# Start-up of the Strassen-style up-projection: earlier T/B22 preparation, later context norm, and unit 1's weight rounding moved to the scalar engine

A Trainium2 kernel in raw Bass, reviewed for correctness before it was run.

## The reference

~~~python
import math
import jax, jax.numpy as jnp
from jax import lax
import numpy as np
D_MODEL = 1024
BATCH = 1
SEQ = 256
DEPTH = 1
DEC_BATCH = 1
DEC_SEQ = 1024
PAST_LEN = 256
GRID_W = 64
EPS = 1e-6
D_HY = 512
HY_SHORT = 3
N_BANDS = 8
FILT_EMB = 1 + 2 * N_BANDS
FILT_HID = 64
DECAY_SLOW = -math.log(1e-2) / 1.5
DECAY_FAST = -math.log(1e-2) / 0.3
D_FN = 512
N_FN_GROUPS = 4
FN_GROUP = D_FN // N_FN_GROUPS
D_RG = 1024
N_RG_BLOCKS = 8
RG_BLOCK = D_RG // N_RG_BLOCKS
RG_CONV = 4
RG_C = 8.0
D_FF = -(-8 * D_MODEL // (3 * 256)) * 256
D_IN = 3 * D_HY + D_FN + 2 * D_RG + 3 * D_MODEL
SPLITS = (3 * D_HY, 3 * D_HY + D_FN, 3 * D_HY + D_FN + D_RG, 3 * D_HY + D_FN + 2 * D_RG)
kernel_name = 'hybrid_hyena_fnet_rglru_prefix_step'
def rmsnorm(x, g):
    xf = x.astype(jnp.float32)
    y = xf * lax.rsqrt(jnp.mean(xf * xf, axis=-1, keepdims=True) + EPS)
    return (y * g.astype(jnp.float32)).astype(x.dtype)
def depthwise_conv(x, w, b, pad_l, pad_r):
    L = x.shape[1]
    xp = jnp.pad(x, ((0, 0), (pad_l, pad_r), (0, 0)))
    out = b
    for k in range(w.shape[0]):
        out = out + xp[:, k:k + L] * w[k]
    return out
def hyena_filters(L, fw1, fb1, fw2, fb2, fw3, ffreq):
    f32 = jnp.float32
    t = jnp.arange(L, dtype=f32) / L
    ang = 2.0 * math.pi * t[:, None] * jnp.arange(1, N_BANDS + 1, dtype=f32)
    feats = jnp.concatenate([t[:, None], jnp.sin(ang), jnp.cos(ang)], axis=-1)
    freq = ffreq.astype(f32)
    h = jnp.sin(freq * (feats @ fw1.astype(f32) + fb1.astype(f32)))
    h = jnp.sin(freq * (h @ fw2.astype(f32) + fb2.astype(f32)))
    h = (h @ fw3.astype(f32)).reshape(L, 2, 2, D_HY)
    deltas = jnp.linspace(DECAY_SLOW, DECAY_FAST, D_HY, dtype=f32)
    h = h * jnp.exp(-t[:, None] * deltas)[:, None, None, :]
    fwd = h[:, :, 0]
    bwd = h[1:, :, 1][::-1]
    k = jnp.concatenate([fwd, jnp.zeros((1, 2, D_HY), f32), bwd], axis=0)
    k = k * lax.rsqrt(jnp.sum(k * k, axis=0, keepdims=True) + EPS)
    return jnp.fft.rfft(k, axis=0)
def fft_conv(z, kf):
    L = z.shape[1]
    zf = jnp.fft.rfft(z, n=2 * L, axis=1)
    return jnp.fft.irfft(zf * kf, n=2 * L, axis=1)[:, :L]
def hyena_branch(u, conv_w, conv_b, kf, bias):
    u = depthwise_conv(u, conv_w, conv_b, HY_SHORT // 2, HY_SHORT - 1 - HY_SHORT // 2).astype(jnp.float32)
    v, x1, x2 = jnp.split(u, 3, axis=-1)
    bias = bias.astype(jnp.float32)
    z = x1 * (fft_conv(v, kf[:, 0]) + bias[0] * v)
    z = x2 * (fft_conv(z, kf[:, 1]) + bias[1] * z)
    return z
def fnet_branch(u):
    B, L, _ = u.shape
    g = u.astype(jnp.float32).reshape(B, L, N_FN_GROUPS, FN_GROUP)
    return jnp.real(jnp.fft.fft2(g, axes=(1, 3), norm='ortho')).reshape(B, L, D_FN)
def _lin_combine(e1, e2):
    a1, b1 = e1
    a2, b2 = e2
    return a1 * a2, a2 * b1 + b2
def rglru_scan(x, w_r, b_r, w_i, b_i, lam, h0, reverse, reset):
    f32 = jnp.float32
    B, L, _ = x.shape
    xb = x.reshape(B, L, N_RG_BLOCKS, RG_BLOCK)
    r = jax.nn.sigmoid(jnp.einsum('blnc,ncd->blnd', xb, w_r.astype(f32)).reshape(B, L, D_RG) + b_r.astype(f32))
    i = jax.nn.sigmoid(jnp.einsum('blnc,ncd->blnd', xb, w_i.astype(f32)).reshape(B, L, D_RG) + b_i.astype(f32))
    log_a = -RG_C * r * jax.nn.softplus(-lam.astype(f32))
    a = jnp.exp(log_a)
    mult = jnp.sqrt(-jnp.expm1(2.0 * log_a))
    if reset:
        mult = mult.at[:, L - 1 if reverse else 0].set(1.0)
    A, Bc = lax.associative_scan(_lin_combine, (a, mult * (i * x)), axis=1, reverse=reverse)
    h = Bc + A * h0[:, None, :]
    final = h[:, 0] if reverse else h[:, -1]
    return h, final
def trunk_layer(x, mod, rg_h0, reset, lp):
    (n1, n2, w_in, hcw, hcb, fw1, fb1, fw2, fb2, fw3, ffreq, hbias, w_a, w_b,
     rcw, rcb, wr, br, wi, bi, lam, w_c, w_o, w_gu, w_down) = lp
    dt = x.dtype
    L = x.shape[1]
    sh1, sc1, g1, sh2, sc2, g2 = jnp.split(mod[:, None, :].astype(dt), 6, axis=-1)
    h = rmsnorm(x, n1) * (1 + sc1) + sh1
    u = h @ w_in
    u_hy, u_fn, u_rx, u_ry, u_g = jnp.split(u, SPLITS, axis=-1)
    kf = hyena_filters(L, fw1, fb1, fw2, fb2, fw3, ffreq)
    y_a = hyena_branch(u_hy, hcw, hcb, kf, hbias).astype(dt) @ w_a
    y_b = fnet_branch(u_fn).astype(dt) @ w_b
    xr = depthwise_conv(u_rx, rcw, rcb, RG_CONV // 2, RG_CONV - 1 - RG_CONV // 2).astype(jnp.float32)
    h_f, s_f = rglru_scan(xr, wr[0], br[0], wi[0], bi[0], lam[0], rg_h0[:, 0], False, reset)
    h_b, s_b = rglru_scan(xr, wr[1], br[1], wi[1], bi[1], lam[1], rg_h0[:, 1], True, reset)
    y_c = ((h_f + h_b).astype(dt) * jax.nn.gelu(u_ry)) @ w_c
    ga, gb, gc = jnp.split(jax.nn.sigmoid(u_g), 3, axis=-1)
    x = x + g1 * ((ga * y_a + gb * y_b + gc * y_c) @ w_o)
    h = rmsnorm(x, n2) * (1 + sc2) + sh2
    gt, up = jnp.split(h @ w_gu, 2, axis=-1)
    x = x + g2 * ((jax.nn.silu(gt) * up) @ w_down)
    return x, jnp.stack([s_f, s_b], axis=1)
def setup_inputs(seed: int = 0) -> dict:
    key = jax.random.key(seed)
    ks = iter(jax.random.split(key, 48))
    def nrm(shape, scale):
        return jax.random.normal(next(ks), shape, jnp.float32) * scale
    D = D_MODEL
    lam_u = jax.random.uniform(next(ks), (DEPTH, 2, D_RG), jnp.float32, 0.9, 0.999)
    return {
        'x_prompt': nrm((BATCH, SEQ, D), 1.0),
        'x_sample': nrm((DEC_BATCH, DEC_SEQ, D), 1.0),
        'c': nrm((DEC_BATCH, D), 1.0),
        'state_rglru': nrm((DEC_BATCH, DEPTH, 2, D_RG), 0.5),
        'c_ctx': nrm((D,), 1.0),
        'norm1_g': 1.0 + nrm((DEPTH, D), 0.02),
        'norm2_g': 1.0 + nrm((DEPTH, D), 0.02),
        'w_ada': nrm((DEPTH, D, 6 * D), 0.5 * D ** -0.5),
        'b_ada': nrm((DEPTH, 6 * D), 0.01),
        'w_in': nrm((DEPTH, D, D_IN), D ** -0.5),
        'hy_conv_w': nrm((DEPTH, HY_SHORT, 3 * D_HY), HY_SHORT ** -0.5),
        'hy_conv_b': nrm((DEPTH, 3 * D_HY), 0.01),
        'hy_f_w1': nrm((DEPTH, FILT_EMB, FILT_HID), FILT_EMB ** -0.5),
        'hy_f_b1': nrm((DEPTH, FILT_HID), 0.1),
        'hy_f_w2': nrm((DEPTH, FILT_HID, FILT_HID), FILT_HID ** -0.5),
        'hy_f_b2': nrm((DEPTH, FILT_HID), 0.1),
        'hy_f_w3': nrm((DEPTH, FILT_HID, 4 * D_HY), FILT_HID ** -0.5),
        'hy_f_freq': 1.0 + nrm((DEPTH, FILT_HID), 0.1),
        'hy_bias': nrm((DEPTH, 2, D_HY), 0.1),
        'w_a': nrm((DEPTH, D_HY, D), D_HY ** -0.5),
        'w_b': nrm((DEPTH, D_FN, D), D_FN ** -0.5),
        'rg_conv_w': nrm((DEPTH, RG_CONV, D_RG), RG_CONV ** -0.5),
        'rg_conv_b': nrm((DEPTH, D_RG), 0.01),
        'rg_wr': nrm((DEPTH, 2, N_RG_BLOCKS, RG_BLOCK, RG_BLOCK), RG_BLOCK ** -0.5),
        'rg_br': nrm((DEPTH, 2, D_RG), 0.01),
        'rg_wi': nrm((DEPTH, 2, N_RG_BLOCKS, RG_BLOCK, RG_BLOCK), RG_BLOCK ** -0.5),
        'rg_bi': nrm((DEPTH, 2, D_RG), 0.01),
        'rg_lam': jnp.log(lam_u) - jnp.log1p(-lam_u),
        'w_c': nrm((DEPTH, D_RG, D), D_RG ** -0.5),
        'w_o': nrm((DEPTH, D, D), D ** -0.5),
        'w_gu': nrm((DEPTH, D, 2 * D_FF), D ** -0.5),
        'w_down': nrm((DEPTH, D_FF, D), D_FF ** -0.5),
        'final_g': 1.0 + nrm((D,), 0.02),
    }
def reference(x_prompt, x_sample, c, state_rglru, c_ctx, norm1_g, norm2_g, w_ada, b_ada, w_in,
              hy_conv_w, hy_conv_b, hy_f_w1, hy_f_b1, hy_f_w2, hy_f_b2, hy_f_w3, hy_f_freq, hy_bias,
              w_a, w_b, rg_conv_w, rg_conv_b, rg_wr, rg_br, rg_wi, rg_bi, rg_lam, w_c, w_o,
              w_gu, w_down, final_g):
    xp = x_prompt
    xs = x_sample
    ctx_states = []
    for l in range(DEPTH):
        lp = (norm1_g[l], norm2_g[l], w_in[l], hy_conv_w[l], hy_conv_b[l], hy_f_w1[l], hy_f_b1[l],
              hy_f_w2[l], hy_f_b2[l], hy_f_w3[l], hy_f_freq[l], hy_bias[l], w_a[l], w_b[l],
              rg_conv_w[l], rg_conv_b[l], rg_wr[l], rg_br[l], rg_wi[l], rg_bi[l], rg_lam[l],
              w_c[l], w_o[l], w_gu[l], w_down[l])
        mod_ctx = jax.nn.silu(c_ctx[None, :]) @ w_ada[l] + b_ada[l]
        mod_lat = jax.nn.silu(c) @ w_ada[l] + b_ada[l]
        xp, st = trunk_layer(xp, mod_ctx, jnp.zeros((xp.shape[0], 2, D_RG), jnp.float32), True, lp)
        ctx_states.append(st)
        xs, _ = trunk_layer(xs, mod_lat, state_rglru[:, l].astype(jnp.float32), False, lp)
    y_prompt = rmsnorm(xp, final_g)
    y_sample = rmsnorm(xs, final_g)
    new_state_rglru = jnp.stack(ctx_states, axis=1).astype(x_prompt.dtype)
    return (y_prompt, y_sample, new_state_rglru)
_drawn_inputs = setup_inputs
def setup_inputs(seed=0):
    import zlib
    import numpy as np
    out = dict(_drawn_inputs(seed))
    spreads = {}
    factors = {'state_rglru': 8.0,
     'norm1_g': 3.687,
     'norm2_g': 8.0,
     'rg_br': 29.325,
     'rg_bi': 26.166,
     'final_g': 7.554,
     'rg_conv_b': 6.258}
    for name, (base, spread) in spreads.items():
        noise = np.random.default_rng([zlib.crc32(name.encode()), seed]).standard_normal(out[name].shape)
        drawn = base * np.exp(spread * noise) if base else spread * noise
        out[name] = __import__('jax').numpy.asarray(drawn.astype(out[name].dtype))
    for name, factor in factors.items():
        out[name] = (out[name] * factor).astype(out[name].dtype)
    return out
~~~

## The kernel before

This version passed the check below.

Parts that the change does not touch are left out, as marked.

~~~python
import math
from contextlib import ExitStack
import numpy as np
import concourse.bass as bass
from concourse import mybir
F32 = mybir.dt.float32
F32R = mybir.dt.float32r
ALU = mybir.AluOpType
ACT = mybir.ActivationFunctionType
AX_X = mybir.AxisListType.X
P = 128
D = 1024
KD = D // P
LAT, CTX = 1024, 256
T = LAT + CTX
NL, NC = LAT // P, CTX // P
NT = NL + NC
PIECES = [(0, 512, 0), (512, 1024, 0), (1024, 1280, 1)]
SEQS = [(0, LAT, 0), (LAT, T, 1)]
D_HY = 512
CH = D_HY // P
D_FF = 2816
FF = D_FF // P
EPS = 1e-6
RG_C = 8.0
FILT_EMB, FILT_HID = 17, 64
FH = 9 + 3
PAD_LAT, PAD_CTX, PAD_T = 2, 2 + LAT + 2, 2 + LAT + 2 + CTX + 2
HALF_GROUPS = 24
ADA_FIRST = 8
ROWS_FIRST = ADA_FIRST // 2
QUAD, QUADS = 32, 4
U_BY_ACT = [n < 2 * KD and n % KD in (1, 3, 5) for n in range(3 * KD)]
def u_made(n, by_act):
    return U_BY_ACT[:n + 1].count(by_act)
HALF_TILES = ((0, 1, 4, 5, 8, 9), (2, 3, 6, 7, 8, 9))
HALF_T = 6 * P
HALF_PIECES = [(0, 512), (512, HALF_T)]
FIRST_MIX = 3
MIX_BANKS = 5
V_N1, V_N2, V_FG, V_BADA = 0, KD, 2 * KD, 3 * KD
V_HY = V_BADA + 48
V_LAM = V_HY + 64
V_HB = V_LAM + 2 * KD
V_SEL = V_HB + 8
V_ALL = V_SEL + 2
R_MATS = 512
R_CONV, R_CONVB, R_BR, R_BI, R_ST = 0, 4, 5, 7, 9
R_VECS = 11
TILES_L1, TILES_L2, TILES_L3 = 16, 16, 24
TILES_A, TILES_C, TILES_O = 4, 8, 8
# ... lines 52 to 54 left out
MIX_TILES = OUT_TILE0 + 2 * TILES_A + TILES_C + TILES_O
OUT_BANKS = 4
OUT_LATE = KD - 2
OUT_ORDER = [list(range(KD)), list(range(KD)), list(range(1, KD)) + [0]]
NORM_AT = {2: (0,), 3: (1, 2), 4: (3, 4), 5: (5, 6), 6: (7, 8)}
UNITS = FF
HALF = 512
KH = KD // 2
DOWN_TILE0 = MIX_TILES + 2 * UNITS
N_TILES = DOWN_TILE0 + FF
DOWN_FIRST, DOWN_STEP = 2, 4
DOWN_GROUPS = [list(range(0, DOWN_FIRST))] + [list(range(d, d + DOWN_STEP)) for d in range(DOWN_FIRST, FF, DOWN_STEP)]
ACT_ROWS = 8
RAW_SLOTS = 3
END_BANKS = 4
TWO_PI = [6.28125, 0.0019353071795864769]
ROUND = 1.5 * 2.0 ** 23
PI_BELOW = 3.1415925
SCRATCH = [("hy_s", (16, P, T)), ("k_s", (8, P, 2 * FH * P)), ("gate_s", (24, P, T)), ("za_s", (CH, P, T)),
           ("zb_s", (CH, P, T)), ("zc_s", (KD, P, T)), ("act_s", (FF, P, T)),
           ("x1_s", (P, T))]
COS = [math.cos(math.pi * k / 8) for k in range(5)]
SIN = [math.sin(math.pi * k / 8) for k in range(5)]
# ... lines 78 to 242 left out
HAS_IMAG = [1 <= q <= 7 or q == 10 for q in range(FH)]
IMAG_AT = {q: (19 if q == 10 else 11 + q) for q in range(FH) if HAS_IMAG[q]}
SINGLES = (0, 8, 9, 11)
PAIRS = [(2, 4), (6, 10), (1, 3), (5, 7)]
BLOCKS = [((0, 2, 4, 6), slice(0, 8, 2)), ((8, 9, 10, 11), slice(8, 12)), ((1, 3, 5, 7), slice(1, 8, 2))]
def build_program(nc, dr):
    ctx = ExitStack()
    with ctx:
        def sem(name):
            return ctx.enter_context(nc.semaphore(name))
        def sb(stack, name, shape, dt=F32):
            return stack.enter_context(nc.sbuf_tensor(name, shape, dt))
# ... lines 255 to 280 left out
        banks = ctx.enter_context(nc.psum_tensor("ps", [P, 8 * 512], F32))
# ... lines 282 to 438 left out
        def early(name):
            early_sems.append(early_stack.enter_context(nc.semaphore(name)))
# ... lines 441 to 498 left out
        early_stack.close()
        o_done = [sem(f"o_done{b}") for b in range(OUT_BANKS)]
        o_free = [sem(f"o_free{b}") for b in range(OUT_BANKS)]
        sq_summed = sem("sq_summed")
        u2_ready, h2_hi, h2_ready = sem("u2_ready"), sem("h2_hi"), sem("h2_ready")
        shift_diff = sem("shift_diff")
        b_ready, b22_hi, b22_ready = sem("b_ready"), sem("b22_hi"), sem("b22_ready")
        t1_made, t1_hi, t1_ready = sem("t1_made"), sem("t1_hi"), sem("t1_ready")
        t2_made, t2_hi, t2_ready = sem("t2_made"), sem("t2_hi"), sem("t2_ready")
        t3_made, t3_hi, t3_ready = sem("t3_made"), sem("t3_hi"), sem("t3_ready")
        t4_made, t4_hi, t4_ready = sem("t4_made"), sem("t4_hi"), sem("t4_ready")
        s12_made, s34_made, u_rounded = sem("s12_made"), sem("s34_made"), sem("u_rounded")
        s4_first, down_rounded = sem("s4_first"), sem("down_rounded")
        s12_rounded, s34_rounded = sem("s12_rounded"), sem("s34_rounded")
        g_split, u_split, s12_split, s34_split = sem("g_split"), sem("u_split"), sem("s12_split"), sem("s34_split")
        pool_hi = sem("pool_hi")
        a_done, b_done, c_done, d_done = sem("a_done"), sem("b_done"), sem("c_done"), sem("d_done")
        cg_done, cu_done = sem("cg_done"), sem("cu_done")
        a_snapped, p5_snapped = sem("a_snapped"), sem("p5_snapped")
        c11_made, c12_made, c21_made, c22_made = sem("c11_made"), sem("c12_made"), sem("c21_made"), sem("c22_made")
        g0_silu, g1_silu, cg_silu = sem("g0_silu"), sem("g1_silu"), sem("cg_silu")
        cu_used = sem("cu_used")
        acts_made, acts_stored = sem("acts_made"), sem("acts_stored")
        row_stored, row_back = sem("row_stored"), sem("row_back")
        row_loaded = [sem(f"row_loaded{r}") for r in range(2)]
        act_in = [sem(f"act_in{r}") for r in range(RAW_SLOTS)]
        ahi_ready, act_ready = sem("ahi_ready"), sem("act_ready")
        down_split = sem("down_split")
        f_done = [sem(f"f_done{b}") for b in range(8)]
        f_free = [sem(f"f_free{b}") for b in range(8)]
# ... lines 529 to 532 left out
        FILT_UNIT = (0, 1, 2, 3)
        SQUARES_UNIT = 4
        ROW_UNIT = tuple(range(5, 5 + ROWS_FIRST))
        TURN_UNIT = 5 + ROWS_FIRST
# ... lines 537 to 544 left out
        NORM_BANKS = (1, 2, 3)
        LAST = UNITS - 1
        LAST_GROUP = len(DOWN_GROUPS) - 1
        BANK_A, BANK_B, BANK_C, BANK_D, BANK_CG, BANK_CU = 0, 1, 2, 3, 7, 4
        DIFF = V_HY
        END_SUM = (ps[7][:, 0:8], ps[7][:, 8:16], ps[7][:, 16:20])
        END_RSTD = (ps[4][:, 0:512], ps[5][:, 0:512], ps[6][:, 0:256])
# ... lines 552 to 570 left out
        Z_ORDER = [2, 3, 0, 1] + list(range(4, 16))
# ... lines 572 to 579 left out
        LAST_INVERSE = (u3.bank(14 + 13), u3.nth(CH - 1, 14 + 13) + 1)
# ... lines 581 to 584 left out
        THIRD = 2
# ... lines 586 to 592 left out
        def _(sp):
            def load_tile(t, slot):
                sp.dma_start(w_raw[slot][:], stream[t]).then_inc(raw_in[slot], 16)
            def load_ahead(t, slot):
                sp.wait_ge(split_done, t + 1)
# ... lines 598 to 768 left out
            def load_unit(j, first=False):
                sp.wait_ge(g_split, j + 1)
                if first:
                    sp.wait_ge(s34_split, 1)
                else:
                    sp.wait_ge(s34_made, j)
                sp.dma_start(w_raw[0][:], stream[2 * j + (MIX_TILES + 2)]).then_inc(raw_in[0], 16)
                sp.wait_ge(u_split, j + 1)
                sp.dma_start(w_raw[1][:], stream[2 * j + (MIX_TILES + 3)]).then_inc(raw_in[1], 16)
            def store_act(j):
                sp.wait_ge(acts_made, 3 * j + 3)
                sp.dma_start(dr["act_s"][j], act_v).then_inc(acts_stored, 16)
            sp.wait_ge(s12_split, 1)
            load_tile(MIX_TILES + 1, 1)
            v = 2 * KD + OUT_ORDER[2].index(KD - 1)
# ... lines 784 to 797 left out
            for d in DOWN_GROUPS[1][0:2]:
                sp.wait_ge(down_split, d - 1)
                load_tile(DOWN_TILE0 + d, d % 2)
            store_act(LAST)
            sp.wait_ge(acts_stored, 16 * UNITS)
            sp.dma_start(act_v, dr["x1_s"]).then_inc(row_back, 16)
            sp.dma_start(ident_end[:], dr["ident"]).then_inc(ident_in, 16)
            for d in range(DOWN_FIRST, FF):
# ... lines 806 to 809 left out
                if d not in DOWN_GROUPS[1][0:2]:
                    sp.wait_ge(down_split, d - 1)
                    load_tile(DOWN_TILE0 + d, d % 2)
            Y_PARTS = ((8,), (4, 8), (2, 4, 6, 8))
            for p, (a, e, _) in enumerate(PIECES):
                for lo, hi in zip((0,) + Y_PARTS[p], Y_PARTS[p]):
                    sp.wait_ge(y_out, KD * p + hi)
                    sp.dma_start(dr["y"][:, lo:hi, a:e], x1[:, lo:hi, a:e]).then_inc(y_stored, 16)
            sp.wait_ge(y_stored, 16 + 16 * sum(len(parts) for parts in Y_PARTS))
        @block.gpsimd
        def _(pool):
# ... lines 821 to 828 left out
            r_done = []
            def split(t, slot, hi, lo):
                pool.wait_ge(raw_in[slot % 2], t * 8 + (16 - 8 * (slot % 2)))
                nc.gpsimd.tensor_tensor(hi[:], w_raw[slot % 2][:], zero_col[:].to_broadcast([P, D]),
                                        ALU.add).then_inc(pool_step, 1)
# ... lines 834 to 866 left out
            for m in range(TILES_O):
                if m in (1, 2):
                    pool.wait_ge(*branch_done(sum(chunks[:len(chunks) - 2 + m]) - 1, 2))
                split(OUT_TILE0 + len(chunks) + m, m, wo_hi[m], wo_lo[m])
            def halves(raw, hi, lo, made, count):
                nc.gpsimd.tensor_tensor(hi[:], raw[:], zero_col[:].to_broadcast([P, D]), ALU.add).then_inc(pool_hi, 1)
                pool.wait_ge(pool_hi, count)
                nc.gpsimd.tensor_tensor(lo[:], raw[:], hi[:].bitcast(F32), ALU.subtract).then_inc(made, 1)
            def remainder(src, hi, lo, made):
                nc.gpsimd.tensor_tensor(lo, src, hi.bitcast(F32), ALU.subtract).then_inc(made, 1)
            s_flat = s_raw[:, :, :].rearrange("p a c -> p (a c)")
            raw0 = 8 * MIX_TILES
# ... lines 879 to 887 left out
            def t4_remainder(i):
                pool.wait_ge(t4_hi, i + 1)
                nc.gpsimd.tensor_tensor(T4[i][1], u_st[:, KH + i, :], T4[i][0].bitcast(F32),
                                        ALU.subtract).then_inc(t4_ready, 1)
            v = 2 * KD + OUT_ORDER[2].index(1)
            pool.wait_ge(o_done[v % OUT_BANKS], v // OUT_BANKS + 1)
            pool.wait_ge(raw_in[0], raw0 + 16)
            halves(w_raw[0], w_hi[0], w_lo[0], g_split, 1)
            pool.wait_ge(raw_in[1], raw0 + 16)
            g_raw = [w_raw[0][:, 0:HALF], w_raw[0][:, HALF:D]]
            u_raw = [w_raw[1][:, 0:HALF], w_raw[1][:, HALF:D]]
            nc.gpsimd.tensor_tensor(u_raw[1], u_raw[0], u_raw[1], ALU.add).then_inc(pool_hi, 1)
            nc.gpsimd.tensor_tensor(u2_s[:], g_raw[0], u_raw[0], ALU.subtract).then_inc(pool_hi, 1)
            pool.wait_ge(pool_hi, 3)
            pool.wait_ge(g_split, 1)
            nc.gpsimd.tensor_tensor(g_raw[0], u_raw[1], g_raw[0], ALU.subtract).then_inc(s12_made, 1)
            pool.wait_ge(s12_made, 1)
            nc.gpsimd.tensor_tensor(g_raw[1], g_raw[1], g_raw[0], ALU.subtract).then_inc(s4_first, 1)
            for i in range(1, 4):
                add_square_ctx(i)
            pool.wait_ge(s12_rounded, 1)
            remainder(w_raw[1][:, HALF:D], w_hi[1][:, 0:HALF], w_lo[1][:, 0:HALF], pool_hi)
            pool.wait_ge(pool_hi, 4)
            remainder(w_raw[0][:, 0:HALF], w_hi[1][:, HALF:D], w_lo[1][:, HALF:D], s12_split)
            add_square_ctx(4)
            t1_remainder(0)
            add_square_ctx(5)
            t1_remainder(1)
            add_square_ctx(6)
            add_square_ctx(7)
            t4_remainder(0)
            t4_remainder(1)
            pool.wait_ge(u_rounded, 1)
            remainder(w_raw[1][:], u_hi[:], u_lo[:], u_split)
            pool.wait_ge(s34_rounded, 1)
            remainder(u2_s[:], s34_hi[:, 0:HALF], s34_lo[:, 0:HALF], pool_hi)
            pool.wait_ge(pool_hi, 5)
            remainder(w_raw[0][:, HALF:D], s34_hi[:, HALF:D], s34_lo[:, HALF:D], s34_split)
            with pool.Fori(1, UNITS) as j:
                pool.wait_ge(raw_in[0], 16 * j + (raw0 + 16))
                pool.wait_ge(cg_done, j)
                halves(w_raw[0], w_hi[0], w_lo[0], g_split, 2 * j + 4)
                pool.wait_ge(s12_rounded, j + 1)
                remainder(s_flat, w_hi[1][:], w_lo[1][:], s12_split)
                pool.wait_ge(raw_in[1], 16 * j + (raw0 + 32))
                pool.wait_ge(c_done, j)
                pool.wait_ge(cu_done, j)
                halves(w_raw[1], u_hi, u_lo, u_split, 2 * j + 5)
                pool.wait_ge(s34_rounded, j + 1)
                remainder(s_flat, s34_hi[:], s34_lo[:], s34_split)
            for d in range(FF):
                g = group_of(d)
                if d == 0:
                    pool.wait_ge(cg_done, UNITS)
                elif d == 1:
                    pool.wait_ge(a_done, 3 * LAST + 2)
                elif g == 1:
                    pool.wait_ge(a_done, 3 * UNITS)
                else:
                    b, use = down_bank(g - 2, 2, KD - 1)
                    pool.wait_ge(f_done[b], use + 1)
                pool.wait_ge(raw_in[d % 2], raw0 + 16 * UNITS + 16 + 16 * (d // 2) + 16 * (d % 2))
                hi, lo = down_slots(g)[d if g == 0 else (d - DOWN_FIRST) % DOWN_STEP]
                if g == 1:
                    pool.wait_ge(down_rounded, d - DOWN_FIRST + 1)
                    remainder(w_raw[d % 2][:], hi[:], lo[:], down_split)
                else:
                    halves(w_raw[d % 2], hi, lo, down_split, 2 * UNITS + 4 + d - (DOWN_STEP if g else 0))
        @block.tensor
        def _(pe):
            mm = nc.tensor.matmul
            def split_product(out, w_pair, x_pair, first, last, onto=False):
                mm(out, w_pair[0], x_pair[0], start=first, stop=False, skip_group_check=onto)
                mm(out, w_pair[0], x_pair[1], start=False, stop=False, skip_group_check=onto)
                return mm(out, w_pair[1], x_pair[0], start=False, stop=last, skip_group_check=onto)
            def projection(use, ws, xs, cols, made=None, pieces=(0, 1, 2)):
                for b in pieces:
                    a, e, _ = PIECES[b]
                    pe.wait_ge(proj_free[b], use)
                    for k, (w, x) in enumerate(zip(ws, xs)):
# ... lines 968 to 973 left out
            def projection_tile(t, slot, made=None, pieces=(0, 1, 2)):
                pe.wait_ge(split_done, t + 1)
                projection(t + 1, [(w_hi[slot], w_lo[slot])] * KD, h_pairs,
                           [slice(k * P, k * P + P) for k in range(KD)], made, pieces)
            def mix_unit(units, it, j):
# ... lines 979 to 1255 left out
            narrow_tiles(OUT_TILE0 + 12, 16)
            def norm2_sum(p):
                a, e, _ = PIECES[p]
                b = NORM_BANKS[p]
# ... lines 1260 to 1295 left out
            def product(bank, w, at, xs, start, done, made=None):
                for i in range(KH):
# ... lines 1298 to 1300 left out
                    ins = split_product(ps[bank][:, 0:HALF], [w[0][:, cols], w[1][:, cols]], xs[i],
                                        start and i == 0, i == KH - 1, not start)
                ins.then_inc(done, 1)
            def context_product(bank, w, done, first):
# ... lines 1305 to 1310 left out
                ins.then_inc(done, 1)
            W_G, W_U, W_S12, W_S34 = (w_hi[0], w_lo[0]), (u_hi, u_lo), (w_hi[1], w_lo[1]), (s34_hi, s34_lo)
            def context(j, first=False):
                if not first:
                    pe.wait_ge(cg_silu, j)
                context_product(BANK_CG, W_G, cg_done, first)
                pe.wait_ge(u_split, j + 1)
                if not first:
                    pe.wait_ge(cu_used, j)
                context_product(BANK_CU, W_U, cu_done, False)
            def up_unit(j, first=False):
                pe.wait_ge(g_split, j + 1)
                if first:
                    pe.wait_ge(o_free[BANK_B], 3 * KD // OUT_BANKS)
                    pe.wait_ge(h2_ready, KD)
                else:
                    pe.wait_ge(c11_made, j)
                product(BANK_B, W_G, HALF, B21, True, b_done)
                if first:
                    pe.wait_ge(o_free[BANK_A], 3 * KD // OUT_BANKS)
                else:
                    pe.wait_ge(a_snapped, 3 * j)
                    pe.wait_ge(c22_made, j)
                product(BANK_A, W_G, 0, B11, True, a_done)
                pe.wait_ge(s12_split, j + 1)
                if first:
                    norm2_sum(2)
                    pe.wait_ge(o_free[BANK_D], 3 * KD // OUT_BANKS)
                else:
                    pe.wait_ge(c12_made, j)
                product(BANK_D, W_S12, 0, T1, True, d_done, t1_ready if first else None)
                pe.wait_ge(a_snapped, 3 * j + 1)
                product(BANK_A, W_S12, HALF, T2, False, a_done, t2_ready if first else None)
                if not first:
                    context(j)
                else:
                    pe.wait_ge(u_split, j + 1)
                if first:
                    pe.wait_ge(o_free[BANK_C], 3 * KD // OUT_BANKS)
                else:
                    pe.wait_ge(c21_made, j)
                product(BANK_C, W_U, HALF, T4, True, c_done, t4_ready if first else None)
                pe.wait_ge(s34_split, j + 1)
                pe.wait_ge(p5_snapped, j + 1)
                product(BANK_D, W_S34, HALF, B22, False, d_done, b22_ready if first else None)
# ... lines 1356 to 1359 left out
            up_unit(0, first=True)
            with pe.Fori(1, UNITS) as j:
                up_unit(j)
            after_up = {BANK_A: (c22_made, UNITS), BANK_B: (c11_made, UNITS), BANK_C: (c21_made, UNITS),
                        BANK_D: (c12_made, UNITS), BANK_CG: (cg_silu, UNITS), BANK_CU: (cu_used, UNITS)}
            def down(g, p, m):
                a, e, _ = PIECES[p]
# ... lines 1367 to 1372 left out
                for q, d in enumerate(ds):
                    if p == 0 and m == 0:
                        pe.wait_ge(down_split, d + 1)
                        pe.wait_ge(act_ready, split_count(d))
                    ins = split_product(ps[b][:, 0:e - a], [w[:, m * P:(m + 1) * P] for w in slots[q]],
# ... lines 1378 to 1407 left out
        def _(act):
# ... lines 1409 to 1685 left out
            raw0 = 8 * MIX_TILES
            def norm2_root(p):
                a, e, _ = PIECES[p]
                b = NORM_BANKS[p]
# ... lines 1690 to 1700 left out
            def shift(i):
                return mod[:, 3 * KD + KH + i, 0:1]
            def round_b22(i):
                act.wait_ge(t3_made, i + 1)
                wo_free(3 + i // 2)
                fn(B22[i][0], half_b[i % 2], ACT.Identity, bias=shift(i)).then_inc(b22_hi, 1)
            def round_t1(i):
                act.wait_ge(t1_made, i + 1)
                fn(T1[i][0], u_st[:, i, :], ACT.Copy).then_inc(t1_hi, 1)
            def round_t2(i):
                act.wait_ge(t4_made, i + 1)
                fn(T2[i][0], half_b[i % 2], ACT.Identity, bias=shift(i)).then_inc(t2_hi, 1)
            def round_t3(i):
                act.wait_ge(t3_made, i + 1)
                act.wait_ge(shift_diff, 1)
                wo_free(5 + i // 2)
                fn(T3[i][0], t_ab[:, i % 2, :], ACT.Identity, bias=vec[:, DIFF + i:DIFF + i + 1]).then_inc(t3_hi, 1)
            def round_t4(i):
                act.wait_ge(t4_made, i + 1)
                wo_free((7, 0)[i // 2])
                fn(T4[i][0], u_st[:, KH + i, :], ACT.Copy).then_inc(t4_hi, 1)
            ROUND_AT = {3: ((round_b22, 0), (round_t1, 0)), 4: ((round_b22, 1), (round_t1, 1)),
                        5: ((round_t2, 0), (round_t3, 0)), 6: ((round_t2, 1), (round_t3, 1))}
            for p, (a, e, _) in enumerate(PIECES):
                for i, m in enumerate(OUT_ORDER[p]):
                    v = KD * p + i
                    act.wait_ge(o_free[v % OUT_BANKS], v // OUT_BANKS + 1)
                    if p < 2 and v > 1 and i:
                        act.wait_ge(sq_summed, (KD - 1) * p + i - 1)
                    elif p == 2 and i:
                        act.wait_ge(sq_summed, (KD - 1) * p + max(i - 2, 0))
                    fn(sq_slot(p, i) if i else sq_sum[p], x1[:, m, a:e], ACT.Square).then_inc(sq_ready, 1)
                    if p == 1:
                        if i == min(NORM_AT):
                            norm2_root(0)
                        for k in NORM_AT.get(i, ()):
                            if k < KD:
                                norm2_round(0, k)
                    if p == 2:
                        if i == 1:
                            norm2_root(1)
                        if i == 2:
                            act.wait_ge(s12_made, 1)
                            wo_free(2)
                            own(fn(w_hi[1][:, 0:HALF], w_raw[1][:, HALF:D], ACT.Copy))
                            fn(w_hi[1][:, HALF:D], w_raw[0][:, 0:HALF], ACT.Copy).then_inc(s12_rounded, 1)
                        for made, k in ROUND_AT.get(i, ()):
                            made(k)
            round_t4(0)
            round_t4(1)
            for i in range(2, KH):
                round_b22(i)
                round_t1(i)
            act.wait_ge(sq_summed, 3 * (KD - 1))
            act.wait_ge(a_done, 1)
            fn(p1_s[:], ps[BANK_A][:, 0:HALF], ACT.Copy).then_inc(a_snapped, 1)
            norm2_root(2)
            round_t2(2)
            round_t4(2)
            round_t2(3)
            act.wait_ge(raw_in[1], raw0 + 32)
            act.wait_ge(t1_ready, KH)
            fn(u_hi[:], w_raw[1][:], ACT.Copy).then_inc(u_rounded, 1)
            round_t4(3)
            round_t3(2)
            round_t3(3)
            s_flat = s_raw[:, :, :].rearrange("p a c -> p (a c)")
            def gate_first(j):
                act.wait_ge(c11_made, j + 1)
                fn(p1_s[:], p1_s[:], ACT.Silu).then_inc(g0_silu, 1)
            def u2_snapshot(j, first=False):
                act.wait_ge(a_done, 3 * j + 2)
                if first:
                    act.wait_ge(pool_hi, 5)
                fn(u2_s[:], ps[BANK_A][:, 0:HALF], ACT.Copy).then_inc(a_snapped, 1)
            def round_s12(j):
                act.wait_ge(s12_made, j + 1)
                fn(w_hi[1][:], s_flat, ACT.Copy).then_inc(s12_rounded, 1)
            def gate_context(j):
                act.wait_ge(cg_done, j + 1)
                fn(act_v[:, LAT:T], ps[BANK_CG][:, 0:CTX], ACT.Silu).then_inc(cg_silu, 1)
            def gate_second(j):
# ... lines 1783 to 1786 left out
            def up_unit(j):
                act.wait_ge(s34_made, j)
                act.wait_ge(a_done, 3 * j)
                fn(s34_hi[:], s_flat, ACT.Copy).then_inc(s34_rounded, 1)
                act.wait_ge(a_done, 3 * j + 1)
                act.wait_ge(acts_made, 3 * j)
# ... lines 1793 to 1797 left out
                u2_snapshot(j)
            act.wait_ge(t4_ready, KH)
            act.wait_ge(s4_first, 1)
            own(fn(s34_hi[:, 0:HALF], u2_s[:], ACT.Copy))
            fn(s34_hi[:, HALF:D], w_raw[0][:, HALF:D], ACT.Copy).then_inc(s34_rounded, 1)
            act.wait_ge(d_done, 1)
            act.wait_ge(row_stored, 16)
            act.wait_ge(b_ready, KH)
            fn(act_v[:, HALF:LAT], ps[BANK_D][:, 0:HALF], ACT.Copy).then_inc(p5_snapped, 1)
            u2_snapshot(0, first=True)
            for k in range(KD):
                norm2_round(2, k)
            gate_first(0)
            round_s12(1)
            gate_second(0)
            gate_context(0)
            with act.Fori(1, LAST) as j:
                up_unit(j)
                round_s12(j + 1)
                gate_context(j)
                gate_second(j)
            up_unit(LAST)
            gate_context(LAST)
            def act_round_first(d):
                hi = h_hi[:, act_row(d), :]
                raw = (h_hi, h_lo)[d][:, 0:3, 0:HALF].bitcast(F32)
                act.wait_ge(cu_done, UNITS)
                act.wait_ge(row_loaded[d], 48)
                fn(hi[:, 0:LAT].rearrange("p (a c) -> p a c", a=2), raw[:, 0:2, :], ACT.Copy).then_inc(ahi_ready, 1)
                fn(hi[:, LAT:T], raw[:, 2, 0:CTX], ACT.Copy).then_inc(ahi_ready, 1)
            for d in range(DOWN_FIRST):
                act_round_first(d)
            gate_second(LAST)
            for d in range(DOWN_FIRST, FF):
                g = group_of(d)
                if g == 1:
                    act.wait_ge(act_ready, split_count(DOWN_FIRST - 1))
                    act.wait_ge(a_done, 3 * UNITS)
                else:
                    b, use = down_bank(g - 2, 2, KD - 1)
# ... lines 1838 to 1841 left out
                if g == 1:
                    act.wait_ge(raw_in[d % 2], raw0 + 16 * UNITS + 16 + 16 * (d // 2) + 16 * (d % 2))
                    fn(down_slots(g)[n][0][:], w_raw[d % 2][:], ACT.Copy).then_inc(down_rounded, 1)
            def end_square(p, k):
                a, e, _ = PIECES[p]
# ... lines 1847 to 1859 left out
            def end_diag(p):
# ... lines 1861 to 1869 left out
                ins.then_inc(diag3_ready, 1)
            act.wait_ge(down_split, FF)
            for p in range(3):
                for k in range(KD):
# ... lines 1874 to 1881 left out
        def _(dve):
# ... lines 1883 to 2195 left out
            def split_z(n):
# ... lines 2197 to 2202 left out
                else:
                    hi, lo = z2_hi[:, n % 12, :], z2_lo[:, n % 12, :]
                tt(lo, raw_z(n)[0][:], hi.bitcast(F32), ALU.subtract).then_inc(z_split, 1)
            def l3_pass(c, last):
                for order in range(2):
# ... lines 2208 to 2302 left out
            def add_square(p, i):
# ... lines 2304 to 2307 left out
                tt(sq_sum[p], sq_sum[p], sq_o[:, 0:e - a], ALU.add).then_inc(sq_summed, 1)
            def norm2_root(p):
                a, e, _ = PIECES[p]
                b = NORM_BANKS[p]
# ... lines 2312 to 2326 left out
            def scaled(out, k):
                return stt(out, x1[:, k, HALF:LAT], norm_a[:, k, 0:1], mix(NORM_BANKS[1])[:, 0:HALF],
                           ALU.mult, ALU.mult)
            def make_first(i):
                a, b = t_ab[:, i % 2, :], half_b[i % 2]
                if i >= 2:
                    dve.wait_ge(t3_ready, i - 1)
                own.add(scaled(a, i))
                scaled(b, KH + i).then_inc(b_ready, 1)
                own.settle()
                tt(u_st[:, i, :], a, u_st[:, i, :], ALU.subtract).then_inc(t1_made, 1)
                dve.wait_ge(b_ready, i + 1)
                dve.wait_ge(t1_made, i + 1)
                tt(a, b, a, ALU.subtract).then_inc(t3_made, 1)
            def make_second(i):
                b = half_b[i % 2]
                dve.wait_ge(b22_hi, i + 1)
# ... lines 2344 to 2346 left out
                dve.wait_ge(t2_made, i + 1)
                tt(u_st[:, KH + i, :], u_st[:, KH + i, :], b, ALU.subtract).then_inc(t4_made, 1)
            def t1_remainder(i):
                dve.wait_ge(t1_ready, i)
                dve.wait_ge(t1_hi, i + 1)
                tt(T1[i][1], u_st[:, i, :], T1[i][0].bitcast(F32), ALU.subtract).then_inc(t1_ready, 1)
            def t2_remainder(i):
                dve.wait_ge(t2_hi, i + 1)
                stt(T2[i][1], half_b[i % 2], shift(i), T2[i][0].bitcast(F32), ALU.add,
                    ALU.subtract).then_inc(t2_ready, 1)
            def t4_remainder(i):
                dve.wait_ge(t4_ready, i)
                dve.wait_ge(t4_hi, i + 1)
                tt(T4[i][1], u_st[:, KH + i, :], T4[i][0].bitcast(F32), ALU.subtract).then_inc(t4_ready, 1)
            def t3_remainder(i):
                dve.wait_ge(t3_hi, i + 1)
                stt(T3[i][1], t_ab[:, i % 2, :], vec[:, DIFF + i:DIFF + i + 1], T3[i][0].bitcast(F32), ALU.add,
                    ALU.subtract).then_inc(t3_ready, 1)
            g_raw = [w_raw[0][:, 0:HALF], w_raw[0][:, HALF:D]]
            u_raw = [w_raw[1][:, 0:HALF], w_raw[1][:, HALF:D]]
            s_a, s_b = s_raw[:, 0, :], s_raw[:, 1, :]
            raw0 = 8 * MIX_TILES
            def make_s12():
                own(tt(s_a, u_raw[0], u_raw[1], ALU.add))
                return tt(s_b, s_a, g_raw[0], ALU.subtract)
            def make_s34():
                own(tt(s_b, g_raw[1], s_b, ALU.subtract))
                tt(s_a, g_raw[0], u_raw[0], ALU.subtract).then_inc(s34_made, 1)
            T_AT = {2: ((make_first, 0),), 3: ((make_first, 1),), 4: ((make_second, 0),), 5: ((make_second, 1),),
                    6: ((t2_remainder, 0), (t3_remainder, 0), (make_first, 2)),
                    7: ((t2_remainder, 1), (t3_remainder, 1), (make_first, 3))}
            for p, (a, e, seq) in enumerate(PIECES):
                for i, m in enumerate(OUT_ORDER[p]):
                    v = KD * p + i
                    b = v % OUT_BANKS
                    dve.wait_ge(x_loaded[m], 32)
                    dve.wait_ge(o_done[b], v // OUT_BANKS + 1)
                    stt(x1[:, m, a:e], ps[b][:, 0:e - a], mod[:, 2 * KD + m, seq:seq + 1], x1[:, m, a:e],
                        ALU.mult, ALU.add).then_inc(o_free[b], 1)
                    if p < 2 and i >= 2:
                        add_square(p, i - 1)
                    if p < 2 and i == KD - 1:
                        add_square(p, i)
                    if p == 1:
                        if i == min(NORM_AT):
                            norm2_root(0)
                        for k in NORM_AT.get(i, ()):
                            norm2_part(0, k)
                    if p == 2:
                        if i == 1:
                            norm2_root(1)
                            dve.wait_ge(mix_free[4], out_base[4])
                        for made, k in T_AT.get(i, ()):
                            made(k)
            t1_remainder(2)
            t1_remainder(3)
            make_second(2)
            make_second(3)
            t2_remainder(2)
            t2_remainder(3)
            t4_remainder(2)
            t4_remainder(3)
            t3_remainder(2)
            t3_remainder(3)
            def finish_first(j):
                dve.wait_ge(a_snapped, 3 * j + 1)
                dve.wait_ge(b_done, j + 1)
                tt(p1_s[:], ps[BANK_B][:, 0:HALF], p1_s[:], ALU.add).then_inc(c11_made, 1)
            def next_s12(j):
                dve.wait_ge(s34_split, j + 1)
                for slot in range(2):
                    dve.wait_ge(raw_in[slot], 16 * j + (raw0 + 32 + 16 * slot))
                own(make_s12())
                dve.sem_inc(s12_made, 1)
            def finish_context(j, before):
                dve.wait_ge(cg_silu, j + 1)
                dve.wait_ge(cu_done, j + 1)
                tt(act_v[:, LAT:T], act_v[:, LAT:T], ps[BANK_CU][:, 0:CTX], ALU.mult).then_inc(acts_made, 1)
                dve.wait_ge(acts_made, 3 * j + before + 1)
# ... lines 2426 to 2450 left out
            with dve.Fori(1, LAST) as j:
                dve.wait_ge(s12_split, j + 1)
                make_s34()
                finish_first(j)
# ... lines 2455 to 2457 left out
                own.restart()
            dve.wait_ge(s12_split, LAST + 1)
            make_s34()
            finish_first(LAST)
            finish_context(LAST, 0)
            def act_remainder(d):
                hi, lo = h_hi[:, act_row(d), :].bitcast(F32), h_lo[:, act_row(d), :]
                if d < DOWN_FIRST:
# ... lines 2466 to 2469 left out
                    dve.wait_ge(ahi_ready, split_count(d))
                    tt(lo[:, LAT:T], raw[:, 2, 0:CTX], hi[:, LAT:T], ALU.subtract).then_inc(act_ready, 1)
                else:
                    dve.wait_ge(ahi_ready, split_count(d))
                    tt(lo, act_raw[(d - DOWN_FIRST) % RAW_SLOTS][:], hi, ALU.subtract).then_inc(act_ready, 1)
            def add_down(g, p, m):
                a, e, seq = PIECES[p]
# ... lines 2477 to 2510 left out
            SCALE_AT = {0: (0, 1), 1: (2, 3), 2: (4, 5), 3: (6,), 4: (7,)}
# ... lines 2512 to 2568 left out
def kernel(x_prompt, x_sample, c, state_rglru, c_ctx, norm1_g, norm2_g, w_ada, b_ada, w_in,
# ... lines 2570 to 2605 left out
    arrays = {
# ... lines 2607 to 2614 left out
        "f_w2": np.tile(np.asarray(hy_f_w2)[0], (2, 1)),
        "f_vec": np.tile(np.stack([np.asarray(hy_f_b1)[0], np.asarray(hy_f_b2)[0], np.asarray(hy_f_freq)[0]], axis=1),
# ... lines 2617 to 2628 left out
    dr = {k: nc.dram_tensor(f"in_{k}", v.shape, F32, kind="ExternalInput").ap() for k, v in arrays.items()}
    for name, shape in (("y", (P, KD, T)), ("state_out", (P, KD, 2))):
        dr[name] = nc.dram_tensor(f"out_{name}", shape, F32, kind="ExternalOutput").ap()
    for name, shape in SCRATCH:
        dr[name] = nc.dram_tensor(f"scratch_{name}", shape, F32).ap()
# ... lines 2634 to 2639 left out
~~~

## The change

The change shortens the ramp from the output projection into the gate/up units. The second norm root and the preparation of T1 to T4 and B22 each move one output tile earlier. The context norm sum and root move behind the first S12 product, so the tensor engine starts that product sooner. The high halves of unit 1's gate and up weights are rounded on ScalarE, which leaves GpSimd only the remainders, so GpSimd's loop starts at unit 2.

~~~diff
--- before.py
+++ after.py
@@ -507,9 +507,9 @@
         t2_made, t2_hi, t2_ready = sem("t2_made"), sem("t2_hi"), sem("t2_ready")
         t3_made, t3_hi, t3_ready = sem("t3_made"), sem("t3_hi"), sem("t3_ready")
         t4_made, t4_hi, t4_ready = sem("t4_made"), sem("t4_hi"), sem("t4_ready")
         s12_made, s34_made, u_rounded = sem("s12_made"), sem("s34_made"), sem("u_rounded")
-        s4_first, down_rounded = sem("s4_first"), sem("down_rounded")
+        s4_first, down_rounded, g_rounded = sem("s4_first"), sem("down_rounded"), sem("g_rounded")
         s12_rounded, s34_rounded = sem("s12_rounded"), sem("s34_rounded")
         g_split, u_split, s12_split, s34_split = sem("g_split"), sem("u_split"), sem("s12_split"), sem("s34_split")
         pool_hi = sem("pool_hi")
         a_done, b_done, c_done, d_done = sem("a_done"), sem("b_done"), sem("c_done"), sem("d_done")
@@ -922,18 +922,26 @@
             pool.wait_ge(s34_rounded, 1)
             remainder(u2_s[:], s34_hi[:, 0:HALF], s34_lo[:, 0:HALF], pool_hi)
             pool.wait_ge(pool_hi, 5)
             remainder(w_raw[0][:, HALF:D], s34_hi[:, HALF:D], s34_lo[:, HALF:D], s34_split)
-            with pool.Fori(1, UNITS) as j:
+            pool.wait_ge(g_rounded, 1)
+            remainder(w_raw[0][:], w_hi[0][:], w_lo[0][:], g_split)
+            pool.wait_ge(s12_rounded, 2)
+            remainder(s_flat, w_hi[1][:], w_lo[1][:], s12_split)
+            pool.wait_ge(u_rounded, 2)
+            remainder(w_raw[1][:], u_hi[:], u_lo[:], u_split)
+            pool.wait_ge(s34_rounded, 2)
+            remainder(s_flat, s34_hi[:], s34_lo[:], s34_split)
+            with pool.Fori(2, UNITS) as j:
                 pool.wait_ge(raw_in[0], 16 * j + (raw0 + 16))
                 pool.wait_ge(cg_done, j)
-                halves(w_raw[0], w_hi[0], w_lo[0], g_split, 2 * j + 4)
+                halves(w_raw[0], w_hi[0], w_lo[0], g_split, 2 * j + 2)
                 pool.wait_ge(s12_rounded, j + 1)
                 remainder(s_flat, w_hi[1][:], w_lo[1][:], s12_split)
                 pool.wait_ge(raw_in[1], 16 * j + (raw0 + 32))
                 pool.wait_ge(c_done, j)
                 pool.wait_ge(cu_done, j)
-                halves(w_raw[1], u_hi, u_lo, u_split, 2 * j + 5)
+                halves(w_raw[1], u_hi, u_lo, u_split, 2 * j + 3)
                 pool.wait_ge(s34_rounded, j + 1)
                 remainder(s_flat, s34_hi[:], s34_lo[:], s34_split)
             for d in range(FF):
                 g = group_of(d)
@@ -951,9 +959,9 @@
                 if g == 1:
                     pool.wait_ge(down_rounded, d - DOWN_FIRST + 1)
                     remainder(w_raw[d % 2][:], hi[:], lo[:], down_split)
                 else:
-                    halves(w_raw[d % 2], hi, lo, down_split, 2 * UNITS + 4 + d - (DOWN_STEP if g else 0))
+                    halves(w_raw[d % 2], hi, lo, down_split, 2 * UNITS + 2 + d - (DOWN_STEP if g else 0))
         @block.tensor
         def _(pe):
             mm = nc.tensor.matmul
             def split_product(out, w_pair, x_pair, first, last, onto=False):
@@ -1333,13 +1341,14 @@
                     pe.wait_ge(c22_made, j)
                 product(BANK_A, W_G, 0, B11, True, a_done)
                 pe.wait_ge(s12_split, j + 1)
                 if first:
-                    norm2_sum(2)
                     pe.wait_ge(o_free[BANK_D], 3 * KD // OUT_BANKS)
                 else:
                     pe.wait_ge(c12_made, j)
                 product(BANK_D, W_S12, 0, T1, True, d_done, t1_ready if first else None)
+                if first:
+                    norm2_sum(2)
                 pe.wait_ge(a_snapped, 3 * j + 1)
                 product(BANK_A, W_S12, HALF, T2, False, a_done, t2_ready if first else None)
                 if not first:
                     context(j)
@@ -1718,10 +1727,11 @@
             def round_t4(i):
                 act.wait_ge(t4_made, i + 1)
                 wo_free((7, 0)[i // 2])
                 fn(T4[i][0], u_st[:, KH + i, :], ACT.Copy).then_inc(t4_hi, 1)
-            ROUND_AT = {3: ((round_b22, 0), (round_t1, 0)), 4: ((round_b22, 1), (round_t1, 1)),
-                        5: ((round_t2, 0), (round_t3, 0)), 6: ((round_t2, 1), (round_t3, 1))}
+            ROUND_AT = {2: ((round_b22, 0), (round_t1, 0)), 3: ((round_b22, 1), (round_t1, 1)),
+                        4: ((round_t2, 0), (round_t3, 0)), 5: ((round_t2, 1), (round_t3, 1)),
+                        6: ((round_b22, 2), (round_t1, 2)), 7: ((round_b22, 3), (round_t1, 3))}
             for p, (a, e, _) in enumerate(PIECES):
                 for i, m in enumerate(OUT_ORDER[p]):
                     v = KD * p + i
                     act.wait_ge(o_free[v % OUT_BANKS], v // OUT_BANKS + 1)
@@ -1736,9 +1746,9 @@
                         for k in NORM_AT.get(i, ()):
                             if k < KD:
                                 norm2_round(0, k)
                     if p == 2:
-                        if i == 1:
+                        if i == 0:
                             norm2_root(1)
                         if i == 2:
                             act.wait_ge(s12_made, 1)
                             wo_free(2)
@@ -1747,15 +1757,11 @@
                         for made, k in ROUND_AT.get(i, ()):
                             made(k)
             round_t4(0)
             round_t4(1)
-            for i in range(2, KH):
-                round_b22(i)
-                round_t1(i)
             act.wait_ge(sq_summed, 3 * (KD - 1))
             act.wait_ge(a_done, 1)
             fn(p1_s[:], ps[BANK_A][:, 0:HALF], ACT.Copy).then_inc(a_snapped, 1)
-            norm2_root(2)
             round_t2(2)
             round_t4(2)
             round_t2(3)
             act.wait_ge(raw_in[1], raw0 + 32)
@@ -1763,8 +1769,9 @@
             fn(u_hi[:], w_raw[1][:], ACT.Copy).then_inc(u_rounded, 1)
             round_t4(3)
             round_t3(2)
             round_t3(3)
+            norm2_root(2)
             s_flat = s_raw[:, :, :].rearrange("p a c -> p (a c)")
             def gate_first(j):
                 act.wait_ge(c11_made, j + 1)
                 fn(p1_s[:], p1_s[:], ACT.Silu).then_inc(g0_silu, 1)
@@ -1807,9 +1814,15 @@
             u2_snapshot(0, first=True)
             for k in range(KD):
                 norm2_round(2, k)
             gate_first(0)
+            act.wait_ge(raw_in[0], raw0 + 32)
+            act.wait_ge(cg_done, 1)
+            fn(w_hi[0][:], w_raw[0][:], ACT.Copy).then_inc(g_rounded, 1)
             round_s12(1)
+            act.wait_ge(raw_in[1], raw0 + 48)
+            act.wait_ge(cu_done, 1)
+            fn(u_hi[:], w_raw[1][:], ACT.Copy).then_inc(u_rounded, 1)
             gate_second(0)
             gate_context(0)
             with act.Fori(1, LAST) as j:
                 up_unit(j)
@@ -2371,11 +2384,11 @@
                 return tt(s_b, s_a, g_raw[0], ALU.subtract)
             def make_s34():
                 own(tt(s_b, g_raw[1], s_b, ALU.subtract))
                 tt(s_a, g_raw[0], u_raw[0], ALU.subtract).then_inc(s34_made, 1)
-            T_AT = {2: ((make_first, 0),), 3: ((make_first, 1),), 4: ((make_second, 0),), 5: ((make_second, 1),),
-                    6: ((t2_remainder, 0), (t3_remainder, 0), (make_first, 2)),
-                    7: ((t2_remainder, 1), (t3_remainder, 1), (make_first, 3))}
+            T_AT = {1: ((make_first, 0),), 2: ((make_first, 1),), 3: ((make_second, 0),), 4: ((make_second, 1),),
+                    5: ((t2_remainder, 0), (t3_remainder, 0), (make_first, 2)),
+                    6: ((t2_remainder, 1), (t3_remainder, 1), (make_first, 3))}
             for p, (a, e, seq) in enumerate(PIECES):
                 for i, m in enumerate(OUT_ORDER[p]):
                     v = KD * p + i
                     b = v % OUT_BANKS
@@ -2392,9 +2405,9 @@
                             norm2_root(0)
                         for k in NORM_AT.get(i, ()):
                             norm2_part(0, k)
                     if p == 2:
-                        if i == 1:
+                        if i == 0:
                             norm2_root(1)
                             dve.wait_ge(mix_free[4], out_base[4])
                         for made, k in T_AT.get(i, ()):
                             made(k)
~~~

## The check

The check is the build for the chip, then a run in the instruction-level simulator with its race detector on. The run must end, and the outputs must be finite and agree with the reference within bounds. The ways it can end:

A. it passes
B. a data race: two accesses to the same memory (SBUF, PSUM or DRAM) that nothing orders, a PSUM bank conflict among them
C. a semaphore race: a wait that different increments can meet, or an increment or clear that is not ordered with a wait and can change what the wait sees
D. deadlock or hang: instructions wait on each other for ever, whether the build finds the cycle, the simulator stops, or the run times out
E. NaN or inf turns up in an output or on the way
F. wrong values: finite, but they differ from the reference by more than the check allows
G. a read of memory that was never written or still holds another tile's data, or an access out of bounds
H. the build refuses the kernel: no space, an operand or instruction that the hardware rules do not allow, or a check of the builder such as low-precision accumulation
I. the chip stops the program with an error

## The review, before the run

**Rounding of unit 1's gate weights.** ScalarE writes `w_hi[0]` after `act.wait_ge(raw_in[0], raw0 + 32)` and `act.wait_ge(cg_done, 1)`. In unit 0 the readers of `W_G` are the B product, the A product and the CG context product, in PE order, so `cg_done` 1 covers all three. GpSimd writes `w_lo[0]` after `g_rounded` 1 and inherits both orderings. SP reloads `w_raw[0]` only after `g_split` 2, which follows both reads, and after `s34_made` 1 for the DVE reads.

**Rounding of unit 1's up weights.** The old loop waited for both `c_done` and `cu_done`; ScalarE now waits for `cu_done` 1 only. In later units the context comes before the C product, so the wait for `c_done` is needed there. In unit 0 `if not first: context(j)` skips that place, and the context has to come after the C product, so `cu_done` 1 implies that C is done. The load count `raw0 + 48` is right, because unit 0's up tile is loaded twice. Unit 2's reload waits for `u_split` 2.

**Semaphore counts.**
- `pool_hi` is 5 before the loop. At j=2 the waits are 2·2+2=6 and 2·2+3=7, as needed.
- Twenty trips bring `pool_hi` to 45. Down tile 0 waits for 46, tile 1 for 47, and tile 6 for 46+6−4=48, since group 1 uses `remainder` and does not increment it.
- `g_split`, `u_split`, `s12_split` and `s34_split` each reach 2 in the peeled unit. `u_rounded` and `s34_rounded` are awaited at 2, once each.
- No second increment of `cg_done` or `cu_done` can arrive before ScalarE's wait, because PE needs `g_split` 2 or `u_split` 2 first.

**Deadlock in unit 0.** ScalarE now blocks on `cg_done` 1 before `round_s12(1)`. PE's context needs `a_snapped` 2, `p5_snapped`, T3 and the context's `h2`. ScalarE's shares (`u2_snapshot(0, first=True)`, `norm2_round(2, k)`) all come earlier in its stream. The loads need `g_split` 1, `s34_split` 1 and `u_split` 1. GpSimd's peeled order g, s12, u, s34 matches ScalarE's order.

**Shifted T and B22 schedule.**
- DVE step 1 makes T1/T3 for 0; ScalarE rounds B22 and T1 for 0 at step 2.
- DVE step 3 `make_second(0)` needs `b22_hi` 1 from ScalarE step 2; ScalarE step 4 needs `t4_made` 1 from DVE step 3.
- DVE step 5 needs `t2_hi` and `t3_hi` from ScalarE step 4; ScalarE step 6 needs `t3_made` 3 from DVE step 5.
- ScalarE step 7 needs `sq_summed` 19, GpSimd's fifth context square. That waits for `t1_hi` 1 from step 2. No cycle appears.

**Buffers reused.** `OUT_ORDER[2]` uses wo tile 3 at step 2, tile 4 at step 3 and tile 5 at step 4. The `wo_free` calls are therefore already met at the new steps 2, 6 and 4. `make_first(2)` still follows `t2_remainder(0)` and waits for `t3_ready` 1, so `half_b` and `t_ab` are safe.

**Second norm root at step 0.** The DVE releases tile 16 before it blocks, so PE can run through tile 20. PE's `norm2_sum(1)` is not shown; it would have to stand behind tile 21's bank wait to hang. Its input is ready at the end of piece 1, so that is unlikely.

**Context norm.** PE now runs `norm2_sum(2)` after the D product, and ScalarE's root follows `round_t3(3)`. DVE's `norm2_root(2)` is not in the visible code through `t3_remainder(3)`, so it comes after it; the orders agree. The sum writes bank 6, which no product uses. ScalarE's writes of `u_hi`, T2[2..3], T3[2..3] and T4[2..3] are no longer ordered behind the read of `sq_sum[2]`. The waits suggest that these live in freed wo tiles, the h buffers and `u_st`, which the live square sum cannot share.

**Build and numerics.** One semaphore is added. `early_stack` shows that semaphores are recycled; the Trainium skill's overview page gives 256 per core, and the total here is not visible. Copy rounding followed by an exact remainder is already used for `w_hi[1]` and `u_hi`.

**Least trust:** the hidden placement of `norm2_sum(1)`, the hidden home of `sq_sum[2]`, and the semaphore budget.

A 85%, B 5%, C 2%, D 3%, E 0.5%, F 1%, G 0.5%, H 2.5%, I 0.5%

Forecast: A

## The result

The version passed the check. It also gave the right result on a Trainium2 chip.

## Which parts matter

Each of these was run through the same check:

- the change without its part at lines 935 to 955 (from `halves(w_raw[1], u_hi, u_lo, u_split, 2 * j + 5)`) of the kernel before: deadlocked ("DeadlockException: Deadlock detected! / simulate(): machine quiescent with 10 timeline(s) still parked — deadlock: /   core 0 I-10176: parked on SemWait { wait: SyncWait { sync_type: semaphore, id: 246, ant_name: Some("s12_made"), wait_mode: sem_ge_reg, wait_value: None, wait_reg: Some("Activation_tmp_10173") }, receive_overhead_ns: 8 }")
- the change without its part at lines 1811 to 2396 (from `round_s12(1)`) of the kernel before: deadlocked ("DeadlockException: Deadlock detected! / simulate(): machine quiescent with 11 timeline(s) still parked — deadlock: /   core 0 I-10142: parked on SemWait { wait: SyncWait { sync_type: semaphore, id: 247, ant_name: Some("s34_made"), wait_mode: sem_ge_reg, wait_value: None, wait_reg: Some("Activation_Activation___fori_10135_i_snap_10138") }, receive_overhead_ns: 4 }")

## Why

**The handover of unit 1's rounding.** GpSimd now starts unit 1 with `pool.wait_ge(g_rounded, 1)`, and ScalarE supplies it with `fn(w_hi[0][:], w_raw[0][:], ACT.Copy).then_inc(g_rounded, 1)`. The load counts are the old loop's waits at j=1: raw0+32 for gate and raw0+48 for up. Before overwriting `w_hi[0]`, ScalarE waits for `cg_done` 1. GpSimd's write of `w_lo[0]` inherits that order. For `u_hi`, `act.wait_ge(cu_done, 1)` replaces the two waits on `c_done` and `cu_done`. That suffices if unit 0's C product precedes its CU product in PE order. The line placing unit 0's context is not printed, but the clean race check agrees.

One run shows that GpSimd's side needs ScalarE's; the reverse was not run. It removed the part starting at `round_s12(1)`, which also took back DVE's earlier steps. In ScalarE's code the waiter is `act.wait_ge(s34_made, j)`, the first line of its `up_unit`, after the whole start-up. In GpSimd's code the holder is the wait for `g_rounded`, before any unit-1 remainder. With nothing to raise `g_rounded`, `s12_split` stays at 1. DVE's first loop trip waits for `s12_split` 2 ahead of `make_s34()`, so `s34_made` stays 0. ScalarE therefore parks at j=1, and the tool names `s34_made` with a loop register.

**The count of `pool_hi`.** Five increments precede the peeled unit, which adds none because its `remainder` calls raise `g_split`, `s12_split`, `u_split` and `s34_split` instead. At j=2 the `halves` calls wait for 6 and 7, the sixth and seventh increments. Twenty trips reach 45; down tile 0 waits for 46 and tile 6 for 46+6−4=48.

The other run put back `2 * j + 5` and `2 * UNITS + 4`. At j=2 GpSimd's up `halves` then waits for 9 while `pool_hi` is 7, and its own later instructions are the only source of more. The holder is that call, ahead of the `s34_split` remainder in the same trip. The waiter is ScalarE's `round_s12(j + 1)`, after `up_unit(j)`. DVE's `next_s12` needs `s34_split` before it raises `s12_made`, which is the semaphore named. The old down-tile constant lies behind that hang, so its own effect was not run.

**ScalarE's new wait closes no cycle.** `cg_done` 1 needs no unit-1 weights. In the run without ScalarE's new unit-1 rounding, ScalarE still passed `gate_context(0)`, which waits for `cg_done` 1, although no unit-1 weights were split. There that wait stood after `round_s12(1)` and `gate_second(0)`; that `cg_done` 1 also comes without these two is shown by the clean pass.

**The earlier T and B22 steps.** The same run had ScalarE's new order against DVE's old one, and ScalarE still reached its loop. So ScalarE's earlier roundings do not depend on DVE's shift for progress. With both shifted, DVE's `make_second(0)` at step 3 needs `b22_hi` 1 from ScalarE's step 2, and ScalarE's step 4 needs the resulting `t4_made` 1; each wait points backwards.

**The context norm.** `norm2_sum(2)` now follows the first D product while that bank is live, so its output must be another bank. `FIRST_MIX = 3` and `NORM_BANKS = (1, 2, 3)` suggest bank 6, whereas `BANK_D` is 3. Had the sum landed in bank 3, D would have been damaged (not run).

**Not settled.** The norm move and DVE's shift were not run alone. The bank mapping, the home of `sq_sum[2]` and the place of `norm2_sum(1)` are not printed; the clean pass supports them without showing the lines.

## On a chip

On a chip engines and DMAs may drift differently from the modelled timing; the Trainium skill's page on PSUM says that two engines on one bank and quadrant at once raise an error instead of stalling, so the moved norm sum must be kept apart from other engines' accesses by semaphores. This version also gave the right result on a Trainium2 chip; how many runs that covers is not shown.

## The review in hindsight

The forecast was right. The deciding step was the count "At j=2 the waits are 2·2+2=6 and 2·2+3=7, as needed", carried on to 46, 47 and 48 for the down tiles. The run with the old up and down constants shows that this count matters. The check that "GpSimd's peeled order g, s12, u, s34 matches ScalarE's order" concerned the other essential part. The second run confirms that ScalarE's share must be present; it did not test the order.

One real flaw: "The sum writes bank 6, which no product uses" is stated as read, but the helper that maps `NORM_BANKS` to PSUM is not printed. It is an inference from `FIRST_MIX`, and it carries the safety of running the sum after the D product. It belonged in the list of least trusted places.

The argument that `cu_done` 1 implies C is done was worded as an inference ("has to come after the C product"), which was fair. The doubts about `sq_sum[2]`, `norm2_sum(1)` and the number of semaphores were also marked as unseen. The clean pass bears them out without printing the lines.

## What to carry to other kernels

When a trip is peeled from a loop and some of its increments of a counter disappear because the work moves to another engine, recount every later wait on the shared counter, in the loop and after it: here the old constant in the loop asked for 9 where the counter stood at 7, and the machine stopped. Check that the new producer's increment and the consumer's wait are both present and that their orders on the two engines close no cycle. The semaphore a deadlock names may be several engines away, so walk back from it until a wait is found whose increment does not exist, comes later on the same engine, or lies behind a wait already on the path.
